# A change to a kernel

A Trainium2 kernel in Tile. Each change is traced through the code before it is run; then its result is given, and at the end why.

## The inputs

From the reference program:

~~~python
D_MODEL = 2048
BATCH = 1
SEQ = 512
DEPTH = 1
GDN_HEADS = 8
GDN_HEAD_DIM = 128
GDN_CONV = 4
GDN_CHUNK = 64
GDN_QK = GDN_HEADS * GDN_HEAD_DIM
GDN_V = GDN_HEADS * GDN_HEAD_DIM
GDN_CONV_CH = 2 * GDN_QK + GDN_V
MLA_HEADS = 8
QK_NOPE = 128
QK_ROPE = 64
V_HEAD = 128
Q_LORA = 512
KV_LORA = 512
ROPE_THETA = 10000.0
Q_BLOCK = 128
MAX_POS_OFFSET = 1024
MIX_WIDTH = GDN_V + MLA_HEADS * V_HEAD
D_FF = ((8 * D_MODEL + 3 * 256 - 1) // (3 * 256)) * 256
EPS = 1e-6
IN_WIDTH = GDN_CONV_CH + GDN_V + 2 * GDN_HEADS + Q_LORA + KV_LORA + QK_ROPE
IN_SPLITS = (
    GDN_CONV_CH,
    GDN_CONV_CH + GDN_V,
    GDN_CONV_CH + GDN_V + GDN_HEADS,
    GDN_CONV_CH + GDN_V + 2 * GDN_HEADS,
    GDN_CONV_CH + GDN_V + 2 * GDN_HEADS + Q_LORA,
    GDN_CONV_CH + GDN_V + 2 * GDN_HEADS + Q_LORA + KV_LORA,
)
kernel_name = "hymba_gdn_mla_swiglu_layer"
_drawn_inputs = setup_inputs
def setup_inputs(seed: int = 0) -> dict:
    key = jax.random.key(seed)
    ks = jax.random.split(key, 20)
    L = DEPTH
    f32 = jnp.float32
    def nrm(k, shape, fan_in):
        return jax.random.normal(k, shape, f32) * fan_in ** -0.5
    def gain(k, shape):
        return 1.0 + 0.02 * jax.random.normal(k, shape, f32)
    x = jax.random.normal(ks[0], (BATCH, SEQ, D_MODEL), f32)
    offsets = jax.random.randint(ks[1], (BATCH, 1), 0, MAX_POS_OFFSET, dtype=jnp.int32)
    positions = offsets + jnp.arange(SEQ, dtype=jnp.int32)[None, :]
    attn_norm_w = gain(ks[2], (L, D_MODEL))
    w_in = nrm(ks[3], (L, D_MODEL, IN_WIDTH), D_MODEL)
    conv_w = nrm(ks[4], (L, GDN_CONV, GDN_CONV_CH), GDN_CONV)
    a_log = jnp.log(jax.random.uniform(ks[5], (L, GDN_HEADS), f32, 1.0, 16.0))
    dt = jnp.exp(jax.random.uniform(ks[6], (L, GDN_HEADS), f32, math.log(1e-3), math.log(1e-1)))
    dt_bias = dt + jnp.log(-jnp.expm1(-dt))
    gdn_norm_w = gain(ks[7], (L, GDN_HEAD_DIM))
    q_norm_w = gain(ks[8], (L, Q_LORA))
    w_uq = nrm(ks[9], (L, Q_LORA, MLA_HEADS * (QK_NOPE + QK_ROPE)), Q_LORA)
    kv_norm_w = gain(ks[10], (L, KV_LORA))
    w_ukv = nrm(ks[11], (L, KV_LORA, MLA_HEADS * (QK_NOPE + V_HEAD)), KV_LORA)
    mla_out_norm_w = gain(ks[12], (L, V_HEAD))
    w_out = nrm(ks[13], (L, MIX_WIDTH, D_MODEL), MIX_WIDTH)
    ffn_norm_w = gain(ks[14], (L, D_MODEL))
    w_gate = nrm(ks[15], (L, D_MODEL, D_FF), D_MODEL)
    w_up = nrm(ks[16], (L, D_MODEL, D_FF), D_MODEL)
    w_down = nrm(ks[17], (L, D_FF, D_MODEL), D_FF)
    final_norm_w = gain(ks[18], (D_MODEL,))
    return {"x": x, "positions": positions, "attn_norm_w": attn_norm_w, "w_in": w_in,
            "conv_w": conv_w, "a_log": a_log, "dt_bias": dt_bias, "gdn_norm_w": gdn_norm_w,
            "q_norm_w": q_norm_w, "w_uq": w_uq, "kv_norm_w": kv_norm_w, "w_ukv": w_ukv,
            "mla_out_norm_w": mla_out_norm_w, "w_out": w_out, "ffn_norm_w": ffn_norm_w,
            "w_gate": w_gate, "w_up": w_up, "w_down": w_down, "final_norm_w": final_norm_w}
def setup_inputs(seed=0):
    import zlib
    import numpy as np
    out = dict(_drawn_inputs(seed))
    spreads = {}
    factors = {'gdn_norm_w': 7.977,
     'q_norm_w': 5.173,
     'kv_norm_w': 3.342,
     'mla_out_norm_w': 5.109,
     'ffn_norm_w': 4.606,
     'final_norm_w': 2.835}
    for name, (base, spread) in spreads.items():
        noise = np.random.default_rng([zlib.crc32(name.encode()), seed]).standard_normal(out[name].shape)
        drawn = base * np.exp(spread * noise) if base else spread * noise
        out[name] = __import__('jax').numpy.asarray(drawn.astype(out[name].dtype))
    for name, factor in factors.items():
        out[name] = (out[name] * factor).astype(out[name].dtype)
    return out
~~~

## The kernel

This version passes the check below. Parts that the changes do not touch are left out, as marked.

~~~python
import math
from contextlib import ExitStack
import numpy as np
import concourse.bass as bass
import concourse.tile as tile
from concourse import mybir
from concourse._compat import with_exitstack
F32 = mybir.dt.float32
F32R = mybir.dt.float32r
I32 = mybir.dt.int32
AF = mybir.ActivationFunctionType
ALU = mybir.AluOpType
AX = mybir.AxisListType
PSUM = bass.MemoryType.PSUM
P = 128
S = 512
D = 2048
NT = S // P
KD = D // P
NH = 8
DFF = 5632
NFF = DFF // P
EPS = 1e-6
ROPE_THETA = 10000.0
IN_W = 5200
BA0 = 4096
CQ0 = 4112
CKV0 = 4624
KR0 = 5136
SCALE = 192.0 ** -0.5
ORDER = "0pp0p1pppp01p1"
LAST = "0pp0pp011pppppp1"
BASE = 16
NB = P // BASE
LEVELS = (16, 32, 64)
NEG = -1.0e30
C_UP, C_ONE, C_CAUS = (i * P for i in range(3))
C_LV = 3 * P
C_FREQ = C_LV + len(LEVELS) * P
C_SGN = C_FREQ + 1
C_BLK = C_SGN + 1
C_ROW = C_BLK + NB
C_N = C_ROW + BASE
TWO_PI = 2.0 * math.pi
def _pieces():
    out, rest = [], TWO_PI
    for k in range(3):
        e = math.floor(math.log2(rest))
        q = 2.0 ** (e - 8)
        c = math.floor(rest / q) * q
        out.append(c)
        rest -= c
    out.append(float(np.float32(rest)))
    return out
PI_PARTS = _pieces()
def _constants():
    c = np.zeros((P, C_N), np.float32)
    r = np.arange(P)
    c[:, C_UP:C_UP + P] = r[:, None] <= r[None, :]
    c[:, C_ONE:C_ONE + P] = 1.0
    c[:, C_CAUS:C_CAUS + P] = np.where(r[None, :] <= r[:, None], 0.0, NEG)
    c[:, C_BLK:C_BLK + NB] = r[:, None] // BASE == np.arange(NB)[None, :]
    c[:, C_ROW:C_ROW + BASE] = r[:, None] % BASE == np.arange(BASE)[None, :]
    for i, b in enumerate(LEVELS):
        blk = r // b
        m = (blk[:, None] % 2 == 0) & (blk[None, :] == blk[:, None] + 1)
        c[:, C_LV + i * P:C_LV + (i + 1) * P] = m
    half = 32
    inv = np.float32(ROPE_THETA) ** (-np.arange(half, dtype=np.float32) / np.float32(half))
    c[:, C_FREQ] = inv.astype(np.float32)[r % half]
    c[:, C_SGN] = np.where(r % 64 < 32, 1.0, -1.0)
    return c
@with_exitstack
def layer_kernel(ctx: ExitStack, tc: tile.TileContext, x, positions, w_in, a_log, dt_bias, w_uq, w_ukv,
                 w_out, w_gate, w_up, w_down, final_norm_w, first, consts, out):
    nc = tc.nc
    const = ctx.enter_context(tc.tile_pool(name="const", bufs=1))
    wp = ctx.enter_context(tc.tile_pool(name="wp", bufs=3))
    ps = {}
    ps_stack = ctx.enter_context(ExitStack())
    def banks(**tags):
        ps_stack.close()
        ps.clear()
        for tag, n in tags.items():
            ps[tag] = ps_stack.enter_context(tc.tile_pool(name="ps_" + tag, bufs=n, space=PSUM, reuse_waits="tile"))
    def pbank(tag):
        return ps[tag].tile([P, S], F32, name=tag, tag=tag)
    def acc():
        return pbank("acc")
    def bank():
        return pbank("bank")
    banks(acc=4, bank=4)
    def load_w(src, k, n, dst=None):
        raw = wp.tile([P, 1024], F32, name="raw", tag="raw", bufs=2)
        if dst is None:
            hi = wp.tile([P, 1024], F32R, name="whi", tag="whi")
            lo = wp.tile([P, 1024], F32R, name="wlo", tag="wlo")
        else:
            hi, lo = dst
        v = raw[:, :k * n].rearrange("p (k n) -> p k n", k=k)
        off = 0
        for part in (src if isinstance(src, list) else [src]):
            if len(part.shape) == 4:
                w = part.shape[2] * part.shape[3]
                v4 = v[:, :, off:off + w].rearrange("p k (a n) -> p k a n", a=part.shape[2])
                for j in range(k):
                    nc.sync.dma_start(v4[:, j], part[:, j])
            else:
                w = part.shape[2]
                nc.sync.dma_start(v[:, :, off:off + w], part)
            off += w
        nc.scalar.copy(hi[:, :k * n], raw[:, :k * n])
        nc.vector.tensor_tensor(out=lo[:, :k * n], in0=raw[:, :k * n],
                                in1=hi[:, :k * n].bitcast(F32), op=ALU.subtract)
        return (hi[:, :k * n].rearrange("p (k n) -> p k n", k=k),
                lo[:, :k * n].rearrange("p (k n) -> p k n", k=k))
    def mm3(ps, lh, ll, rh, rl, start, stop):
        nc.tensor.matmul(ps, lhsT=lh, rhs=rh, start=start, stop=False)
        nc.tensor.matmul(ps, lhsT=lh, rhs=rl, start=False, stop=False)
        nc.tensor.matmul(ps, lhsT=ll, rhs=rh, start=False, stop=stop)
    def mm(ps, l, r, start=True, stop=True):
        nc.tensor.matmul(ps, lhsT=l, rhs=r, start=start, stop=stop)
    cst = const.tile([P, C_N], F32, name="cst")
    fst = const.tile([P, P], F32, name="fst")
    hn = const.tile([P, 4, NH], F32, name="hn")
    vec = const.tile([P, 2, P], F32, name="vec")
    rbc = const.tile([P, S], F32, name="rbc")
    nhalf = const.tile([P, 8], F32, name="nhalf")
    ident = fst
    upper = cst[:, C_UP:C_UP + P]
    ones = cst[:, C_ONE:C_ONE + P]
    causal = cst[:, C_CAUS:C_CAUS + P]
    def over_tiles(ap):
        return ap.rearrange("p (o c) -> p o c", o=1).broadcast_to([P, NT, P])
    def rsq(out_ap, in_ap):
        nc.gpsimd.tensor_tensor(out=out_ap, in0=in_ap, in1=nhalf[:, :in_ap.shape[1]], op=ALU.pow)
    w_in_v = w_in.rearrange("(k p) n -> p k n", p=P)
    w_uq_v = w_uq.rearrange("(k p) (h c) -> p k h c", p=P, c=192)
    w_ukv_v = w_ukv.rearrange("(k p) (h c) -> p k h c", p=P, c=256)
    w_out_v = w_out.rearrange("(k p) n -> p k n", p=P)
    wg_v = w_gate.rearrange("(k p) n -> p k n", p=P)
    wu_v = w_up.rearrange("(k p) n -> p k n", p=P)
    wd_v = w_down.rearrange("(k p) n -> p k n", p=P)
    left = ExitStack()
    ctx.enter_context(left)
    right = ExitStack()
    ctx.enter_context(right)
    def pool(stack, name, bufs=1, side=None):
        return stack.enter_context(tc.tile_pool(name=name, bufs=bufs, side=side, reuse_waits="tile"))
    pool(right, "edge", side="right").tile([P, 32], F32, name="edge")
    hT_stack = right.enter_context(ExitStack())
    hpool = pool(hT_stack, "hT", side="right")
    hh = hpool.tile([P, KD, S], F32R, name="hh")
    hl = hpool.tile([P, KD, S], F32R, name="hl")
    xv = x.rearrange("(t p) d -> p t d", p=P)
    ssx = const.tile([P, NT, 4], F32, name="ssx")
    st4 = const.tile([P, 8], F32, name="st4")
    rstd = const.tile([P, NT], F32, name="rstd")
# ... lines 159 to 161 left out
    rows = xp.tile([P, 2, P], F32, name="rows", tag="rows", bufs=1)
    nc.sync.dma_start(rows, first[:, 1:3, :])
    nc.sync.dma_start(fst, first[:, 0, :])
    nc.scalar.dma_start(hn[:, 0, :], a_log.rearrange("(o h) -> o h", o=1).broadcast_to([P, NH]))
    nc.scalar.dma_start(hn[:, 1, :], dt_bias.rearrange("(o h) -> o h", o=1).broadcast_to([P, NH]))
    nc.vector.memset(nhalf, -0.5)
    xc = [xp.tile([P, NT, S], F32, name="xc", tag="xc") for _ in range(4)]
    for c in range(4):
        for o, n in ((0, 256), (256, 256)) if c == 0 else ((0, S),):
            nc.sync.dma_start(xc[c][:, :, o:o + n], xv[:, :, c * S + o:c * S + o + n])
        if c < 3:
            pre.append(load_w(w_in_v[:, 4 * c:4 * c + 4, 0:256], 4, 256))
    nc.sync.dma_start(cst, consts)
    vp = bank()
    nc.tensor.transpose(vp[:, P:P + 42], rows[0:42, 1, :], ident[0:42, 0:42])
    nc.vector.tensor_copy(vec[:, 1, 0:42], vp[:, P:P + 42])
    for k in range(KD):
        c, dk = divmod(k, 4)
        tp = bank()
        for t4 in range(NT):
            nc.tensor.transpose(tp[:, t4 * P:(t4 + 1) * P], xc[c][:, t4, dk * P:(dk + 1) * P], ident)
        wk = vec[:, 1, k:k + 1]
        nc.scalar.mul(hh[:, k, :], tp, wk)
        nc.vector.scalar_tensor_tensor(out=hl[:, k, :], in0=tp, scalar=wk,
                                       in1=hh[:, k, :].bitcast(F32), op0=ALU.mult, op1=ALU.subtract)
    vp = bank()
    nc.tensor.transpose(vp[:, 0:96], rows[0:96, 0, :], ident[0:96, 0:96])
    nc.vector.tensor_copy(vec[:, 0, 0:96], vp[:, 0:96])
    for c in range(4):
        for t4 in range(NT):
            jx = xp.tile([P, S], F32, name="jx", tag="jx", bufs=1)
            nc.scalar.activation(jx, xc[c][:, t4, :], AF.Square, accum_out=ssx[:, t4, c:c + 1])
    nc.vector.tensor_reduce(out=st4[:, 0:4], in_=ssx, op=ALU.add, axis=AX.X)
    nc.vector.tensor_scalar(out=st4[:, 0:4], in0=st4[:, 0:4], scalar1=1.0 / D, scalar2=EPS,
                            op0=ALU.mult, op1=ALU.add)
    rsq(rstd, st4[:, 0:4])
    def rows_of(pl_, col, dst, tag, bufs=1):
        dg = pl_.tile([P, NT, P], F32, name="dg", tag=tag, bufs=bufs)
        rp = bank()
        for t4 in range(NT):
            nc.vector.tensor_scalar(out=dg[:, t4, :], in0=ident, scalar1=col[:, t4:t4 + 1], scalar2=None,
                                    op0=ALU.mult)
            mm(rp[:, t4 * P:(t4 + 1) * P], ones, dg[:, t4, :])
        if dst is not None:
            nc.vector.tensor_copy(dst, rp)
        return rp
    rows_of(xp, rstd, rbc, "dg")
    rstd2 = const.tile([P, NT], F32, name="rstd2")
    nc.vector.tensor_tensor(out=rstd2, in0=rstd, in1=rstd, op=ALU.mult)
    xin.close()
# ... lines 212 to 218 left out
    mixg = pool(mix_stack, "mixg").tile([P, NH, S], F32, name="mixg")
    mla_left = left.enter_context(ExitStack())
    cp = pool(mla_left, "cp")
    cqh = cp.tile([P, NT, S], F32R, name="cqh")
    cql = cp.tile([P, NT, S], F32R, name="cql")
    cosT = cp.tile([P, S], F32, name="cosT")
    sinT = cp.tile([P, S], F32, name="sinT")
    kr = [cp.tile([P, S], F32R, name=f"kr{f}") for f in range(2)]
    gd_stack = left.enter_context(ExitStack())
    gd = pool(gd_stack, "gd", bufs=2)
    dram = gd_stack.enter_context(tc.tile_pool(name="dram", bufs=2, space=bass.MemoryType.DRAM))
    def t4view(ap):
        return ap.rearrange("p (t c) -> p t c", t=NT)
    def split(dst_h, dst_l, src, w=None):
        if w is None:
            nc.scalar.copy(dst_h, src)
            nc.vector.tensor_tensor(out=dst_l, in0=src, in1=dst_h.bitcast(F32), op=ALU.subtract)
        else:
            nc.scalar.mul(dst_h, src, w)
            nc.vector.scalar_tensor_tensor(out=dst_l, in0=src, scalar=w, in1=dst_h.bitcast(F32),
                                           op0=ALU.mult, op1=ALU.subtract)
    def rotate(src, his, los, t1, t2):
        nc.vector.tensor_tensor(out=t1, in0=src, in1=cosT, op=ALU.mult)
        for b in range(4):
            o, i = slice(b * 32, b * 32 + 32), slice((b ^ 1) * 32, (b ^ 1) * 32 + 32)
            nc.vector.tensor_tensor(out=t2[o], in0=src[i], in1=sinT[i], op=ALU.mult)
        nc.gpsimd.tensor_tensor(out=t1, in0=t1, in1=t2, op=ALU.add)
        for f in range(2):
            split(his[f], los[f], t1[64 * f:64 * f + 64])
    def row(name, bufs=2):
        return gd.tile([P, S], F32, name="s_" + name, tag=name, bufs=bufs)
    ba = const.tile([P, NT, 16], F32, name="ba")
    def narrow():
        a = acc()
        for kk in range(2):
            ks = slice(8 * kk, 8 * kk + 8)
            wh, wl = load_w([w_in_v[:, ks, KR0:KR0 + 64], w_in_v[:, ks, BA0:BA0 + 16]], 8, 80)
            for j in range(8):
                k = 8 * kk + j
                mm3(a[0:80, :], wh[:, j, :], wl[:, j, :], hh[:, k, :], hl[:, k, :], k == 0, k == KD - 1)
        n80 = row("es")
        nc.vector.tensor_tensor(out=n80[0:80], in0=a[0:80, :], in1=rbc[0:80], op=ALU.mult)
        tp = bank()
        for t4 in range(NT):
            nc.tensor.transpose(tp[:, t4 * P:t4 * P + 80], n80[0:80, t4 * P:(t4 + 1) * P], ident[0:80, 0:80])
        nc.vector.tensor_copy(ba, t4view(tp)[:, :, 64:80])
        krd = row("R")
        nc.scalar.copy(krd[0:64], n80[0:64])
        nc.scalar.copy(krd[64:128], n80[0:64])
        return krd
    sc = const.tile([P, 10, NT, NH], F32, name="sc")
    ea, tt_, ab, e_, z_, pl, beta, g_, gc, dec = (sc[:, i] for i in range(10))
    egc = const.tile([P, NT, NH], F32, name="egc")
    egl = const.tile([P, NT, NH], F32, name="egl")
    def perhead(row):
        return hn[:, row:row + 1, :].broadcast_to([P, NT, NH])
    gT = gd.tile([40, S], F32R, name="gT", tag="gT", bufs=1)
    sel = const.tile([40, NH], F32R, name="sel")
    def gates():
# ... lines 278 to 296 left out
        nc.vector.scalar_tensor_tensor(out=g_, in0=pl, scalar=-1.0, in1=perhead(2), op0=ALU.mult, op1=ALU.mult)
        gp = bank()
        gf = g_.rearrange("p t h -> p (t h)")
        n32 = NT * NH
        mm(gp[:, 0:n32], upper, gf)
        mm(gp[:, n32:2 * n32], ones, gf)
        gps = gp[:, 0:n32].rearrange("p (t h) -> p t h", t=NT)
        glp = gp[:, n32:2 * n32].rearrange("p (t h) -> p t h", t=NT)
        nc.vector.tensor_copy(gc, gps)
        nc.scalar.activation(egc, gc, AF.Exp)
        nc.scalar.activation(egl, glp, AF.Exp)
        nc.vector.tensor_tensor(out=dec, in0=glp, in1=gc, op=ALU.subtract)
        nc.scalar.activation(dec, dec, AF.Exp)
        tg = bank()
        for t4 in range(NT):
            nc.tensor.transpose(tg[0:8, t4 * P:(t4 + 1) * P], gc[:, t4, :], ident)
        nc.vector.memset(gT.bitcast(I32), 0)
        nc.scalar.copy(gT[0:8], tg[0:8, :])
        nc.vector.tensor_tensor(out=gT[32:40], in0=tg[0:8, :], in1=gT[0:8].bitcast(F32), op=ALU.subtract)
        nc.vector.tensor_copy(sel, ident[0:40, 0:8])
        nc.vector.tensor_copy(sel[32:40], ident[32:40, 32:40])
    def rotary_tables():
        pos = gd.tile([P, S], I32, name="pos", tag="kbe", bufs=1)
        nc.scalar.dma_start(pos, positions.broadcast_to([P, S]))
        ang = row("kdec", 1)
        nq = row("vb", 1)
        nq_h = row("qe", 1)
        nc.vector.tensor_copy(ang, pos)
        nc.vector.tensor_scalar(out=ang, in0=ang, scalar1=cst[:, C_FREQ:C_FREQ + 1], scalar2=None, op0=ALU.mult)
        m1 = 1.5 * 2.0 ** 23
        m2 = 1.5 * 2.0 ** 34
        nc.vector.tensor_scalar(out=nq, in0=ang, scalar1=1.0 / TWO_PI, scalar2=m1, op0=ALU.mult, op1=ALU.add)
        nc.vector.tensor_scalar(out=nq, in0=nq, scalar1=m1, scalar2=None, op0=ALU.subtract)
        nc.vector.tensor_scalar(out=nq_h, in0=nq, scalar1=m2, scalar2=None, op0=ALU.add)
        nc.vector.tensor_scalar(out=nq_h, in0=nq_h, scalar1=m2, scalar2=None, op0=ALU.subtract)
        nc.vector.tensor_tensor(out=nq, in0=nq, in1=nq_h, op=ALU.subtract)
        for cpart in PI_PARTS:
            for part in (nq_h, nq):
# ... lines 335 to 339 left out
        nc.vector.tensor_scalar(out=cosT, in0=cosT, scalar1=-2.0, scalar2=1.0, op0=ALU.mult, op1=ALU.add)
        nc.vector.tensor_scalar(out=sinT, in0=sinT, scalar1=cst[:, C_SGN:C_SGN + 1], scalar2=None, op0=ALU.mult)
    heads = {}
    def project(hp, pre=()):
        heads[hp] = [{"kq": gd.tile([P, 2, S], F32, name="kq", tag="kq")} for _ in range(2)]
        for part in range(4):
            accs = [acc() for _ in range(2)]
            c0 = part * 1024 + hp * 256
            for kk in range(4):
                if part == 0 and kk < len(pre):
                    wh, wl = pre[kk]
                else:
                    wh, wl = load_w(w_in_v[:, 4 * kk:4 * kk + 4, c0:c0 + 256], 4, 256)
                for f in range(2):
# ... lines 354 to 359 left out
            for f in range(2):
                hd = heads[hp][f]
                if part == 3:
                    zt = gd.tile([P, S], F32, name="zt", tag="zt")
# ... lines 364 to 368 left out
                u = gd.tile([P, S + 4], F32, name="u", tag="u", bufs=1)
                y = gd.tile([P, S], F32, name="y", tag="y", bufs=1)
# ... lines 371 to 378 left out
                if part == 2:
                    vt = gd.tile([P, S], F32, name="vt", tag="vt", bufs=3)
                    nc.scalar.activation(vt, y, AF.Silu)
                    hd["v"] = vt
                else:
                    nc.scalar.activation(hd["kq"][:, 1 - part, :], y, AF.Silu)
            yield
    def delta(h):
        hd = heads[h // 2][h % 2]
        kT, qT, vT = hd["kq"][:, 0, :], hd["kq"][:, 1, :], hd["v"]
        def sq(name, bufs=2):
            return gd.tile([P, NT, P], F32, name=name, tag=name, bufs=bufs)
        def small(name, n=NT):
            return gd.tile([P, n], F32, name=name, tag=name)
        junk = gd.tile([P, P], F32, name="junk", tag="junk", bufs=1)
        def transposed(src):
            tp = bank()
            for t4 in range(NT):
                nc.tensor.transpose(tp[:, t4 * P:(t4 + 1) * P], src[:, t4 * P:(t4 + 1) * P], ident)
            return t4view(tp)
        ssk, rk, rk2, s1, s2, s3, ssq = (small(n) for n in ("ssk", "rk", "rk2", "s1", "s2", "s3", "ssq"))
        ktm = transposed(kT)
        for t4 in range(NT):
# ... lines 402 to 404 left out
        nc.vector.tensor_tensor(out=s1, in0=beta[:, :, h], in1=rk2, op=ALU.mult)
        gr = bank()
        mm(gr, sel[:, h:h + 1].broadcast_to([40, P]), gT)
        es, bm = sq("es"), sq("bm", 1)
        nc.vector.tensor_tensor(out=es, in0=t4view(gr), in1=gc[:, :, h:h + 1].broadcast_to([P, NT, P]),
                                op=ALU.subtract)
        nc.scalar.activation(es, es, AF.Abs)
        nc.scalar.activation(es, es, AF.Exp, scale=-1.0)
        qe = gd.tile([P, S], F32, name="qe", tag="qe", bufs=1)
        nc.scalar.activation(qe, gr, AF.Exp)
        for tp in range(2):
            kk = bank()
            kv = kk.rearrange("p (t a c) -> p t a c", t=2, a=2)
            for j in range(2):
                sl = slice((2 * tp + j) * P, (2 * tp + j + 1) * P)
                mm(kv[:, j], kT[:, sl], hd["kq"][:, :, sl])
            for j in range(2):
                t4 = 2 * tp + j
                nc.vector.scalar_tensor_tensor(out=bm[:, t4, :], in0=kv[:, j, 0, :], scalar=s1[:, t4:t4 + 1],
                                               in1=es[:, t4, :], op0=ALU.mult, op1=ALU.mult)
            nc.vector.tensor_tensor(out=es[:, 2 * tp:2 * tp + 2, :], in0=kv[:, :, 1, :],
                                    in1=es[:, 2 * tp:2 * tp + 2, :], op=ALU.mult)
        T, R, Y = sq("T", 1), sq("R"), sq("Y", 1)
        blk = cst[:, C_BLK:C_BLK + NB].rearrange("p (o n q) -> p o n q", o=1, q=1)
        dd = gd.tile([P, NT, BASE], F32, name="dd", tag="dd", bufs=1)
        dr = dram.tile([P, NT * BASE], F32, name="dr", tag="dr")
        rep_ = gd.tile([P, BASE, NT, BASE], F32, name="rep", tag="rep", bufs=1)
        xs = gd.tile([P, BASE, NT], F32, name="xs", tag="xs", bufs=1)
        xt = gd.tile([P, BASE, NT], F32, name="xt", tag="xt", bufs=1)
        nc.vector.tensor_tensor(out=Y.rearrange("p t (n c) -> p t n c", c=BASE),
                                in0=bm.rearrange("p t (n c) -> p t n c", c=BASE),
                                in1=blk.broadcast_to([P, NT, NB, BASE]), op=ALU.mult)
        nc.vector.tensor_reduce(out=dd, in_=Y.rearrange("p t (n c) -> p t c n", c=BASE), op=ALU.add, axis=AX.X)
        nc.scalar.dma_start(dr, dd.rearrange("p t c -> p (t c)"))
        nc.scalar.dma_start(rep_.rearrange("p r t c -> p (r t c)"),
                            dr.rearrange("(n o r) q -> n o (r q)", n=NB, o=1).broadcast_to([NB, BASE, BASE * NT * BASE]))
        nc.gpsimd.tensor_copy(xs, cst[:, C_ROW:C_ROW + BASE].rearrange("p (r o) -> p r o", o=1)
                              .broadcast_to([P, BASE, NT]))
        for c in range(BASE - 1):
            n = BASE - 1 - c
            nc.vector.tensor_tensor(out=xt[:, c + 1:], in0=rep_[:, c + 1:, :, c],
                                    in1=xs[:, c:c + 1, :].broadcast_to([P, n, NT]), op=ALU.mult)
            nc.vector.tensor_tensor(out=xs[:, c + 1:], in0=xs[:, c + 1:], in1=xt[:, c + 1:], op=ALU.subtract)
        nc.vector.tensor_tensor(out=R.rearrange("p t (n c) -> p t n c", c=BASE),
                                in0=xs.rearrange("p r (t o) -> p t o r", o=1).broadcast_to([P, NT, NB, BASE]),
                                in1=blk.broadcast_to([P, NT, NB, BASE]), op=ALU.mult)
        def flip(src, dst):
            fp = bank()
            for t4 in range(NT):
                nc.tensor.transpose(fp[:, t4 * P:(t4 + 1) * P], src[:, t4, :], ident)
            nc.scalar.copy(dst, t4view(fp))
        def cols(ap):
            return ap.rearrange("p (t o) -> p t o", o=1).broadcast_to([P, NT, P])
        rsq(rk, ssk)
        nc.vector.scalar_tensor_tensor(out=s3, in0=s1, scalar=-1.0, in1=egc[:, :, h], op0=ALU.mult, op1=ALU.mult)
        nc.vector.tensor_tensor(out=s2, in0=beta[:, :, h], in1=rk, op=ALU.mult)
        kbe, kdec, vb = sq("kbe", 1), sq("kdec", 1), sq("vb", 1)
        nc.vector.tensor_tensor(out=kbe, in0=ktm, in1=cols(s3), op=ALU.mult)
        for t4 in range(NT):
            nc.scalar.mul(kdec[:, t4, :], ktm[:, t4, :], dec[:, t4, h:h + 1])
        vtm = transposed(vT)
        nc.vector.tensor_tensor(out=vb, in0=vtm, in1=cols(s2), op=ALU.mult)
        qtm = transposed(qT)
        for t4 in range(NT):
            nc.scalar.activation(junk, qtm[:, t4, :], AF.Square, accum_out=ssq[:, t4:t4 + 1])
        nc.gpsimd.tensor_tensor(out=qe, in0=qT, in1=qe, op=ALU.mult)
        nc.gpsimd.tensor_tensor(out=es, in0=es, in1=over_tiles(upper), op=ALU.mult)
        yield
        flip(R, T)
        for i, b in enumerate(LEVELS):
            zp = bank()
            for t4 in range(NT):
                mm(zp[:, t4 * P:(t4 + 1) * P], bm[:, t4, :], R[:, t4, :])
            nc.vector.tensor_tensor(out=Y, in0=t4view(zp),
                                    in1=over_tiles(cst[:, C_LV + i * P:C_LV + (i + 1) * P]), op=ALU.mult)
            dp = bank()
            for t4 in range(NT):
                mm(dp[:, t4 * P:(t4 + 1) * P], T[:, t4, :], Y[:, t4, :])
            odd = R.rearrange("p t c -> p (t c)").rearrange("p (n w b) -> p n w b", w=2, b=b)[:, :, 1, :]
            dodd = dp.rearrange("p (n w b) -> p n w b", w=2, b=b)[:, :, 1, :]
            nc.vector.tensor_tensor(out=odd, in0=odd, in1=dodd, op=ALU.subtract)
            if b != LEVELS[-1]:
                flip(R, T)
        wT = gd.tile([P, S], F32, name="wT", tag="vt", bufs=3)
        w_ps = bank()
        for t4 in range(NT):
            mm(w_ps[:, t4 * P:(t4 + 1) * P], kbe[:, t4, :], R[:, t4, :])
        nc.scalar.copy(wT, w_ps)
        op = bank()
        st = None
        for t4 in range(NT):
            sl = slice(t4 * P, (t4 + 1) * P)
            sp = bank()
            mm(sp[:, 0:P], R[:, t4, :], vb[:, t4, :], True, st is None)
            if st is not None:
                mm(sp[:, 0:P], wT[:, sl], st, False, True)
            vn = gd.tile([P, P], F32, name="vn", tag="vn")
            nc.vector.tensor_copy(vn, sp[:, 0:P])
            if st is not None:
                mm(op[:, sl], qe[:, sl], st, True, False)
            mm(op[:, sl], es[:, t4, :], vn, st is None, True)
            if t4 < NT - 1:
                mm(sp[:, P:2 * P], kdec[:, t4, :], vn)
                s_new = gd.tile([P, P], F32, name="st", tag="st")
                if st is None:
                    nc.vector.tensor_copy(s_new, sp[:, P:2 * P])
                else:
                    nc.vector.scalar_tensor_tensor(out=s_new, in0=st, scalar=egl[:, t4, h:h + 1],
                                                   in1=sp[:, P:2 * P], op0=ALU.mult, op1=ALU.add)
                st = s_new
        sso, f = small("sso"), small("f")
        for t4 in range(NT):
            nc.scalar.activation(junk, op[:, t4 * P:(t4 + 1) * P], AF.Square, accum_out=sso[:, t4:t4 + 1])
        nc.vector.tensor_scalar(out=ssq, in0=ssq, scalar1=EPS, scalar2=EPS * P, op0=ALU.add, op1=ALU.mult)
        nc.vector.scalar_tensor_tensor(out=sso, in0=sso, scalar=1.0 / P, in1=ssq, op0=ALU.mult, op1=ALU.add)
        rsq(f, sso)
        on = sq("kbe", 1)
        for t4 in range(NT):
            nc.vector.tensor_scalar(out=on[:, t4, :], in0=op[:, t4 * P:(t4 + 1) * P], scalar1=f[:, t4:t4 + 1],
                                    scalar2=None, op0=ALU.mult)
        yield
        mp = bank()
        for t4 in range(NT):
            nc.tensor.transpose(mp[:, t4 * P:(t4 + 1) * P], on[:, t4, :], ident)
        nc.vector.scalar_tensor_tensor(out=mixg[:, h, :], in0=mp, scalar=gw, in1=hd["z"], op0=ALU.mult, op1=ALU.mult)
        yield
    def latent(c0, accs):
        for pr in range(2):
            a2 = [acc() for _ in range(2)]
# ... lines 534 to 545 left out
    def normed(accs, w4, h_, l_, direct):
        lat = gd.tile([P, NT, S], F32, name="lat", tag="lat", bufs=1)
        lf = [lat[:, f, :] for f in range(NT)]
        ss = gd.tile([P, S], F32, name="ssl", tag="y", bufs=1)
        for f in range(NT):
            src = accs[f]
            if not direct:
                src = lf[f]
                nc.vector.tensor_copy(src, accs[f])
            if f == 0:
                nc.scalar.activation(ss, src, AF.Square)
            else:
                s2 = gd.tile([P, S + 4], F32, name="s2l", tag="u", bufs=1)
                nc.scalar.activation(s2[:, :S], src, AF.Square)
                nc.vector.tensor_tensor(out=ss, in0=ss, in1=s2[:, :S], op=ALU.add)
        sp = bank()
        for t4 in range(NT):
            mm(sp[:, t4 * P:(t4 + 1) * P], ss[:, t4 * P:(t4 + 1) * P], ones)
        col = gd.tile([P, 8], F32, name="col", tag="col")
        nc.vector.tensor_tensor(out=col[:, 4:8], in0=t4view(sp)[:, :, 0], in1=rstd2, op=ALU.mult)
        nc.vector.tensor_scalar(out=col[:, 4:8], in0=col[:, 4:8], scalar1=1.0 / S, scalar2=EPS,
                                op0=ALU.mult, op1=ALU.add)
        rsq(col[:, 0:4], col[:, 4:8])
        nc.vector.tensor_tensor(out=col[:, 0:4], in0=col[:, 0:4], in1=rstd, op=ALU.mult)
        rows_of(gd, col, ss, "Y")
        for f in range(NT):
            src = accs[f] if direct else lf[f]
            nc.vector.scalar_tensor_tensor(out=lf[f], in0=src, scalar=w4[:, f:f + 1], in1=ss,
                                           op0=ALU.mult, op1=ALU.mult)
            split(h_[:, f, :], l_[:, f, :], lf[f])
    cq_ps, ckv_ps = [], []
    def dense():
        for hp in range(NH // 2):
            yield from project(hp, () if hp else pre)
        yield from latent(CQ0, cq_ps)
        normed(cq_ps, qw, cqh, cql, False)
        yield from latent(CKV0, ckv_ps)
# ... lines 583 to 587 left out
    rotary_tables()
    rotate(krd, [kr[1][0:64], kr[0][64:128]], [kr[0][0:64], kr[1][64:128]], row("es"), row("R"))
    for hp in range(NH // 2):
        d0, d1 = delta(2 * hp), delta(2 * hp + 1)
        for g in ORDER if hp < NH // 2 - 1 else LAST:
            next({"0": d0, "1": d1, "p": fill}[g], None)
    hT_stack.close()
    banks(op=1, score=3, acc=2, bank=2)
    x2 = pool(right, "x2", side="right").tile([P, NT, D], F32, name="x2")
    mla_right = right.enter_context(ExitStack())
    ckp = pool(mla_right, "ckv", side="right")
    ckh = ckp.tile([P, NT, S], F32R, name="ckh")
    ckl = ckp.tile([P, NT, S], F32R, name="ckl")
# ... lines 601 to 603 left out
    def mix_group(slot):
        return tuple(mgp[slot].tile([P, 4, S], F32R, name=f"mg{n}", tag=f"mg{n}") for n in "hl")
    def gdn_group(g):
        mh, ml = mix_group("b")
        for h in range(4):
            split(mh[:, h, :], ml[:, h, :], mixg[:, 4 * g + h, :])
        return mh, ml
    def out_part(k0, mg, c, jo=None):
        cs = slice(c * S, (c + 1) * S)
        ws = [load_w(w_out_v[:, k0 + 2 * kk:k0 + 2 * kk + 2, cs], 2, S) for kk in range(2)]
        for t4 in range(NT):
            sl = slice(t4 * P, (t4 + 1) * P)
            a = acc()
            for k in range(4):
                wh, wl = ws[k // 2]
                mm3(a, mg[0][:, k, sl], mg[1][:, k, sl], wh[:, k % 2, :], wl[:, k % 2, :], k == 0, k == 3)
            nc.vector.tensor_tensor(out=x2[:, t4, cs], in0=a, in1=x2[:, t4, cs], op=ALU.add)
            if jo is not None:
                nc.scalar.activation(jo, x2[:, t4, cs], AF.Square, accum_out=ssx[:, t4, c:c + 1])
# ... lines 623 to 627 left out
    out_part(0, mg_g, 0)
    def proj_lat(src, part, n_out):
        wh, wl = load_w(src, NT, 128 * n_out)
        res = []
        for f in range(n_out):
            a = acc()
            fs = slice(f * P, (f + 1) * P)
            for k in range(NT):
                mm3(a, wh[:, k, fs], wl[:, k, fs], part[0][:, k, :], part[1][:, k, :], k == 0, k == NT - 1)
            res.append(a)
        return res
    def q_pair(hp):
        hs = slice(2 * hp, 2 * hp + 2)
        qn = []
        for a in proj_lat(w_uq_v[:, :, hs, 0:128], (cqh, cql), 2):
            th = mp_.tile([P, S], F32R, name="qnh", tag="qnh")
            tl = mp_.tile([P, S], F32R, name="qnl", tag="qnl")
# ... lines 645 to 647 left out
        qr = [mp_.tile([P, S], F32R, name="qr", tag="qr") for _ in range(2)]
        rotate(a, [qr[0][0:64], qr[1][64:128]], [qr[0][64:128], qr[1][0:64]],
               mp_.tile([P, S], F32, name="t1", tag="t1", bufs=1), mp_.tile([P, S], F32, name="t2", tag="t2", bufs=1))
        return qn, qr
    def k_pair(hp):
        kn = []
        for a in proj_lat(w_ukv_v[:, :, 2 * hp:2 * hp + 2, 0:128], (ckh, ckl), 2):
            th = mp_.tile([P, S], F32R, name="knh", tag="knh")
            tl = mp_.tile([P, S], F32R, name="knl", tag="knl")
            split(th, tl, a)
            kn.append((th, tl))
        return kn
    def v_pair(hp):
        wh, wl = load_w(w_ukv_v[:, :, 2 * hp:2 * hp + 2, 128:256], NT, 256)
        v = mp_.tile([P, NT, 256], F32, name="v", tag="v")
        for tp in range(2):
            a = acc()
            for j in range(2):
                t4 = 2 * tp + j
                sl = slice(t4 * P, (t4 + 1) * P)
                for k in range(NT):
                    mm3(a[:, j * 256:(j + 1) * 256], ckh[:, k, sl], ckl[:, k, sl], wh[:, k, :], wl[:, k, :],
                        k == 0, k == NT - 1)
            nc.scalar.copy(v[:, 2 * tp:2 * tp + 2, :].rearrange("p t c -> p (t c)"), a)
        return v
    def attend(h, qn, qr, kn, v, mg):
        rows = slice(64 * (h % 2), 64 * (h % 2) + 64)
        same, other = kr[h % 2], kr[1 - h % 2]
        nm, ssum, sso, f = (mp_.tile([P, NT], F32, name=n, tag=n) for n in ("nmx", "ssum", "sso", "fo"))
        op = pbank("op")
        for i in range(NT):
# ... lines 679 to 681 left out
            seq = [(qn[0][:, qs], kn[0][:, :n]), (qn[0][:, qs], kn[1][:, :n]), (qn[1][:, qs], kn[0][:, :n]),
                   (qr[:, qs], same[:, :n]), (qr[rows, qs], other[rows, :n])]
            for j, (l, r) in enumerate(seq):
                mm(sp[:, :n], l, r, j == 0, j == len(seq) - 1)
            n = (i + 1) * P
            nc.vector.tensor_tensor(out=sp[:, qs], in0=sp[:, qs], in1=causal, op=ALU.add)
            nc.vector.tensor_reduce(out=nm[:, i:i + 1], in_=sp[:, :n], op=ALU.max, axis=AX.X)
            nc.vector.tensor_scalar(out=nm[:, i:i + 1], in0=nm[:, i:i + 1], scalar1=-SCALE, scalar2=None, op0=ALU.mult)
            pr = mp_.tile([P, S], F32, name="pr", tag="pr")
            nc.scalar.activation(pr[:, :n], sp[:, :n], AF.Exp, bias=nm[:, i:i + 1], scale=SCALE,
                                 accum_out=ssum[:, i:i + 1])
            pp = bank()
            for j in range(i + 1):
                nc.tensor.transpose(pp[:, j * P:(j + 1) * P], pr[:, j * P:(j + 1) * P], ident)
            pt = mp_.tile([P, S], F32, name="pt", tag="pt")
            nc.vector.tensor_copy(pt[:, :n], pp[:, :n])
            for j in range(i + 1):
                mm(op[:, qs], pt[:, j * P:(j + 1) * P], v[:, j, (h % 2) * P:(h % 2 + 1) * P], j == 0, j == i)
        junk = mp_.tile([P, P], F32, name="junk2", tag="junk2", bufs=1)
        for t4 in range(NT):
# ... lines 702 to 706 left out
        on = mp_.tile([P, NT, P], F32, name="on", tag="on", bufs=1)
        for t4 in range(NT):
            nc.vector.tensor_scalar(out=on[:, t4, :], in0=op[:, t4 * P:(t4 + 1) * P], scalar1=f[:, t4:t4 + 1],
                                    scalar2=None, op0=ALU.mult)
        yield
        tp = bank()
        for t4 in range(NT):
            nc.tensor.transpose(tp[:, t4 * P:(t4 + 1) * P], on[:, t4, :], ident)
        split(mg[0][:, h % 4, :], mg[1][:, h % 4, :], tp, mw)
        yield
    mg_a = mix_group("a")
    for hp in range(NH // 2):
        qp, kn, v = q_pair(hp), k_pair(hp), v_pair(hp)
        if hp == 2:
            mg_b = mix_group("b")
        a0, a1 = (attend(2 * hp + f, qp[0][f], qp[1][f], kn[f], v, mg_a if hp < 2 else mg_b) for f in range(2))
        if hp < 2:
            if hp:
                mg_g = gdn_group(hp)
            parts = [(4 * hp, mg_g, c) for c in range(hp == 0, 4)]
        else:
            parts = [(8, mg_a, c) for c in range(2 * hp - 4, 2 * hp - 2)]
        next(a0)
# ... lines 730 to 739 left out
    fh = fpool.tile([P, KD, S], F32R, name="fh")
    fl = fpool.tile([P, KD, S], F32R, name="fl")
    jo = fpool.tile([P, S], F32, name="jo")
    def x2_split(c):
        for k in range(4 * c, 4 * c + 4):
            tp = bank()
            for t4 in range(NT):
                nc.tensor.transpose(tp[:, t4 * P:(t4 + 1) * P], x2[:, t4, k * P:(k + 1) * P], ident)
            split(fh[:, k, :], fl[:, k, :], tp, fw[:, k:k + 1])
# ... lines 749 to 754 left out
    fin = ap_.tile([P, D], F32, name="fin", bufs=1)
    nc.scalar.dma_start(fin, final_norm_w.rearrange("(o d) -> o d", o=1).broadcast_to([P, D]))
    def x2_rstd():
        nc.vector.tensor_reduce(out=st4[:, 0:4], in_=ssx, op=ALU.add, axis=AX.X)
        nc.vector.tensor_scalar(out=st4[:, 0:4], in0=st4[:, 0:4], scalar1=1.0 / D, scalar2=EPS,
                                op0=ALU.mult, op1=ALU.add)
        rsq(rstd, st4[:, 0:4])
        rows_of(ap_, rstd, rbc, "dg")
    NG = NFF // 4
    def gate_up(g):
        ah = ap_.tile([P, 4, S], F32R, name="ah", tag="ah")
        al = ap_.tile([P, 4, S], F32R, name="al", tag="al")
        for pr in range(2):
            c0 = g * S + pr * 256
            gs = []
            for w_v in (wg_v, wu_v):
# ... lines 771 to 781 left out
                for f in range(2):
                    if w_v is wg_v:
                        s = ap_.tile([P, S], F32, name="sg", tag="sg", bufs=4)
# ... lines 785 to 792 left out
    def down(g, ah, al):
        for c in range(4):
            cs = slice(c * S, (c + 1) * S)
            ws = [load_w(wd_v[:, 4 * g + 2 * kk:4 * g + 2 * kk + 2, cs], 2, S) for kk in range(2)]
            for t4 in range(NT):
                sl = slice(t4 * P, (t4 + 1) * P)
                a = bank()
                for k in range(4):
                    wh, wl = ws[k // 2]
                    mm3(a, ah[:, k, sl], al[:, k, sl], wh[:, k % 2, :], wl[:, k % 2, :], k == 0, k == 3)
                nc.vector.scalar_tensor_tensor(out=x2[:, t4, cs], in0=a, scalar=rstd[:, t4:t4 + 1],
                                               in1=x2[:, t4, cs], op0=ALU.mult, op1=ALU.add)
# ... lines 805 to 818 left out
    for t4 in range(NT):
        sl = slice(t4 * P, (t4 + 1) * P)
        s1 = ap_.tile([P, 2], F32, name="s1f", tag="s1f")
        ys = []
        for c in range(4):
# ... lines 824 to 830 left out
            jf = ap_.tile([P, S], F32, name="jf", tag="jf", bufs=1)
            nc.scalar.activation(jf, x2[:, t4, cs], AF.Square, accum_out=ssx[:, t4, c:c + 1])
            y = ap_.tile([P, S], F32, name="yf", tag="sg", bufs=4)
# ... lines 834 to 845 left out
_INS = ["x", "positions", "w_in", "a_log", "dt_bias", "w_uq", "w_ukv", "w_out", "w_gate", "w_up", "w_down"]
_NORMS = ["attn_norm_w", "ffn_norm_w", "q_norm_w", "kv_norm_w", "gdn_norm_w", "mla_out_norm_w"]
def _first(inputs):
    f = np.zeros((P, 3, P), np.float32)
    f[:, 0, :] = np.eye(P)
    f[0:96, 1, :] = np.asarray(inputs["conv_w"])[0].reshape(96, P)
    f[0:42, 2, :] = np.concatenate([np.asarray(inputs[n])[0].reshape(-1, P) for n in _NORMS])
    return f
def kernel(**inputs):
# ... lines 855 to 862 left out
    args = [nc.dram_tensor(n, a.shape, mybir.dt.from_np(a.dtype), kind="ExternalInput").ap()
            for n, a in arrays.items()]
    args.append(nc.dram_tensor("out_0", (S, D), F32, kind="ExternalOutput").ap())
# ... lines 866 to 870 left out
~~~

## The check

Each version is built for the chip and then run in the instruction-level simulator with its race detector on. The run must end, and the outputs must be finite and agree with the reference within bounds. A version can fail by a data race, a semaphore race, a deadlock, NaN or inf, wrong values, a read of memory that it has not written, or a refusal by the build. The simulator fills memory that was never written with NaN and refuses most reads of bytes that still belong to an earlier tile. Tile gives a tile its slot at its first write; tiles of one tag take their slots in the order in which the code first writes them, while other ready work may be reordered; a deadlock over slots is found when the kernel is built.

## Change 1, to the kernel above

~~~diff
--- before.py
+++ after.py
@@ -28,15 +28,16 @@
 CKV0 = 4624
 KR0 = 5136
 SCALE = 192.0 ** -0.5
-ORDER = "0pp0p1pppp01p1"
-LAST = "0pp0pp011pppppp1"
+ORDER = "0ppp0p1ppp01p1"
+LAST = "0ppp0p1ppp01ppp1"
 BASE = 16
 NB = P // BASE
 LEVELS = (16, 32, 64)
 NEG = -1.0e30
+HALF = P // 2
 C_UP, C_ONE, C_CAUS = (i * P for i in range(3))
 C_LV = 3 * P
-C_FREQ = C_LV + len(LEVELS) * P
+C_FREQ = C_LV + (len(LEVELS) - 1) * HALF
 C_SGN = C_FREQ + 1
 C_BLK = C_SGN + 1
 C_ROW = C_BLK + NB
@@ -61,10 +62,10 @@
     c[:, C_CAUS:C_CAUS + P] = np.where(r[None, :] <= r[:, None], 0.0, NEG)
     c[:, C_BLK:C_BLK + NB] = r[:, None] // BASE == np.arange(NB)[None, :]
     c[:, C_ROW:C_ROW + BASE] = r[:, None] % BASE == np.arange(BASE)[None, :]
-    for i, b in enumerate(LEVELS):
+    for i, b in enumerate(LEVELS[:-1]):
         blk = r // b
         m = (blk[:, None] % 2 == 0) & (blk[None, :] == blk[:, None] + 1)
-        c[:, C_LV + i * P:C_LV + (i + 1) * P] = m
+        c[:, C_LV + i * HALF:C_LV + (i + 1) * HALF] = m[:, blk % 2 == 1]
     half = 32
     inv = np.float32(ROPE_THETA) ** (-np.arange(half, dtype=np.float32) / np.float32(half))
     c[:, C_FREQ] = inv.astype(np.float32)[r % half]
@@ -131,7 +132,7 @@
     ones = cst[:, C_ONE:C_ONE + P]
     causal = cst[:, C_CAUS:C_CAUS + P]
     def over_tiles(ap):
-        return ap.rearrange("p (o c) -> p o c", o=1).broadcast_to([P, NT, P])
+        return ap.rearrange("p (o c) -> p o c", o=1).broadcast_to([P, NT, ap.shape[1]])
     def rsq(out_ap, in_ap):
         nc.gpsimd.tensor_tensor(out=out_ap, in0=in_ap, in1=nhalf[:, :in_ap.shape[1]], op=ALU.pow)
     w_in_v = w_in.rearrange("(k p) n -> p k n", p=P)
@@ -195,8 +196,9 @@
     nc.vector.tensor_scalar(out=st4[:, 0:4], in0=st4[:, 0:4], scalar1=1.0 / D, scalar2=EPS,
                             op0=ALU.mult, op1=ALU.add)
     rsq(rstd, st4[:, 0:4])
-    def rows_of(pl_, col, dst, tag, bufs=1):
-        dg = pl_.tile([P, NT, P], F32, name="dg", tag=tag, bufs=bufs)
+    def rows_of(pl_, col, dst, tag, bufs=1, spare=0):
+        dg = pl_.tile([P, S + spare], F32, name="dg", tag=tag, bufs=bufs)
+        dg = dg[:, 0:S].rearrange("p (t c) -> p t c", t=NT)
         rp = bank()
         for t4 in range(NT):
             nc.vector.tensor_scalar(out=dg[:, t4, :], in0=ident, scalar1=col[:, t4:t4 + 1], scalar2=None,
@@ -448,11 +450,6 @@
         nc.vector.tensor_tensor(out=R.rearrange("p t (n c) -> p t n c", c=BASE),
                                 in0=xs.rearrange("p r (t o) -> p t o r", o=1).broadcast_to([P, NT, NB, BASE]),
                                 in1=blk.broadcast_to([P, NT, NB, BASE]), op=ALU.mult)
-        def flip(src, dst):
-            fp = bank()
-            for t4 in range(NT):
-                nc.tensor.transpose(fp[:, t4 * P:(t4 + 1) * P], src[:, t4, :], ident)
-            nc.scalar.copy(dst, t4view(fp))
         def cols(ap):
             return ap.rearrange("p (t o) -> p t o", o=1).broadcast_to([P, NT, P])
         rsq(rk, ssk)
@@ -470,21 +467,28 @@
         nc.gpsimd.tensor_tensor(out=qe, in0=qT, in1=qe, op=ALU.mult)
         nc.gpsimd.tensor_tensor(out=es, in0=es, in1=over_tiles(upper), op=ALU.mult)
         yield
-        flip(R, T)
         for i, b in enumerate(LEVELS):
-            zp = bank()
+            k = HALF if b == HALF else P
+            fp, zp = bank(), bank()
             for t4 in range(NT):
-                mm(zp[:, t4 * P:(t4 + 1) * P], bm[:, t4, :], R[:, t4, :])
-            nc.vector.tensor_tensor(out=Y, in0=t4view(zp),
-                                    in1=over_tiles(cst[:, C_LV + i * P:C_LV + (i + 1) * P]), op=ALU.mult)
+                nc.tensor.transpose(fp[0:k, t4 * k:(t4 + 1) * k], R[0:k, t4, 0:k], ident[0:k, 0:k])
+            nc.scalar.copy(T[0:k, :, 0:k], fp[0:k, 0:NT * k].rearrange("p (t c) -> p t c", t=NT))
+            odd = R.rearrange("p t (n w b) -> p t n w b", w=2, b=b)[:, :, :, 1, :]
+            for t4 in range(NT):
+                mm(zp[0:k, t4 * HALF:(t4 + 1) * HALF], bm[:, t4, 0:k], odd[:, t4])
+            yh = Y[0:k, :, 0:HALF]
+            zv = zp[0:k, 0:NT * HALF].rearrange("p (t c) -> p t c", t=NT)
+            if k == HALF:
+                nc.vector.tensor_copy(yh, zv)
+            else:
+                nc.vector.tensor_tensor(out=yh, in0=zv, op=ALU.mult,
+                                        in1=over_tiles(cst[:, C_LV + i * HALF:C_LV + (i + 1) * HALF]))
             dp = bank()
             for t4 in range(NT):
-                mm(dp[:, t4 * P:(t4 + 1) * P], T[:, t4, :], Y[:, t4, :])
-            odd = R.rearrange("p t c -> p (t c)").rearrange("p (n w b) -> p n w b", w=2, b=b)[:, :, 1, :]
-            dodd = dp.rearrange("p (n w b) -> p n w b", w=2, b=b)[:, :, 1, :]
-            nc.vector.tensor_tensor(out=odd, in0=odd, in1=dodd, op=ALU.subtract)
-            if b != LEVELS[-1]:
-                flip(R, T)
+                mm(dp[0:k, t4 * HALF:(t4 + 1) * HALF], T[0:k, t4, 0:k], yh[:, t4, :])
+            flat = R[0:k].rearrange("p t c -> p (t c)").rearrange("p (n w b) -> p n w b", w=2, b=b)[:, :, 1, :]
+            nc.vector.tensor_tensor(out=flat, in0=flat, op=ALU.subtract,
+                                    in1=dp[0:k, 0:NT * HALF].rearrange("p (n b) -> p n b", b=b))
         wT = gd.tile([P, S], F32, name="wT", tag="vt", bufs=3)
         w_ps = bank()
         for t4 in range(NT):
@@ -518,7 +522,7 @@
         nc.vector.tensor_scalar(out=ssq, in0=ssq, scalar1=EPS, scalar2=EPS * P, op0=ALU.add, op1=ALU.mult)
         nc.vector.scalar_tensor_tensor(out=sso, in0=sso, scalar=1.0 / P, in1=ssq, op0=ALU.mult, op1=ALU.add)
         rsq(f, sso)
-        on = sq("kbe", 1)
+        on = es
         for t4 in range(NT):
             nc.vector.tensor_scalar(out=on[:, t4, :], in0=op[:, t4 * P:(t4 + 1) * P], scalar1=f[:, t4:t4 + 1],
                                     scalar2=None, op0=ALU.mult)
@@ -567,7 +571,7 @@
                                 op0=ALU.mult, op1=ALU.add)
         rsq(col[:, 0:4], col[:, 4:8])
         nc.vector.tensor_tensor(out=col[:, 0:4], in0=col[:, 0:4], in1=rstd, op=ALU.mult)
-        rows_of(gd, col, ss, "Y")
+        rows_of(gd, col, ss, "u", spare=4)
         for f in range(NT):
             src = accs[f] if direct else lf[f]
             nc.vector.scalar_tensor_tensor(out=lf[f], in0=src, scalar=w4[:, f:f + 1], in1=ss,
~~~

### Trace

1. The hunks, in order.
 - `ORDER` and `LAST` are re-sequenced; `HALF = 64` is added; `C_FREQ` moves from column 768 to 512, and the columns after it follow.
 - `_constants` stores two masks of 64 columns instead of three of 128.
 - `over_tiles` broadcasts to `ap.shape[1]` columns.
 - `rows_of` allocates `[P, S + spare]` and views its first 512 columns as `[P, 4, 128]`.
 - `flip` goes. The level loop now makes banks `fp`, `zp`, `dp` and touches T, Y, R in part.
 - `on` becomes `es` instead of a second tile of tag `kbe`.
 - `normed` calls `rows_of` with tag `u` and spare 4 instead of tag `Y`.

2. Schedule strings. `delta` has three printed yields, after preparation, after the scan and after `mixg`. The old ORDER has three 0s, three 1s and 8 p; the new one has 3, 3, 8. LAST has 3, 3, 10 before and after. So every generator is advanced equally often. In both new strings the head-1 preparation comes after the second 0. Single-buffered `bm`, `qe`, `kbe`, `kdec`, `vb`, `T` and `Y` of head 1 are therefore first written after the code of head 0 that last reads them.

3. Can the later "1" make a slot cycle with `project`? `project(hp+1)` writes `kq` (2 slots) while head 1 has yet to read its own. Its write waits for head 1's preparation, holding the single `y`, perhaps `u`, and `acc` banks. Head 1's preparation and head 0's second stage use `bank`, `es`, `bm`, `vt` and other tags, none of them `y`, `u` or `acc`. Tag `vt` has three slots: two `v` tiles and `wT` of head 0. Seven p precede "01" in both ORDER strings, so `wT` of head 1 keeps its distance from the next `v` tiles. The exact yields inside `project` are partly left out. On the printed tags no cycle closes.

4. Constants. `C_LV` = 384, two masks end at 512 = `C_FREQ`. `blk % 2 == 1` selects 64 of 128 columns for b = 16 and b = 32, in ascending order, that is group n, then offset b. Every named column after `C_FREQ` is derived from it, and `cst` is `[P, C_N]`, so the load and the readers move together. Level 64 has no mask, and its branch `k == HALF` reads none.

5. Level b = 16, k = 128. `odd` is `[128, 4, 4, 16]`; `odd[:, t4]` holds 64 columns. `zp` at `t4*64` receives bmᵀ times the odd columns of R, filling columns 0 to 255 (1 KiB of one bank). The moving operand is three-dimensional and the output two-dimensional, both with 64 free elements; partitions come from dim 0 and later dims are element steps, which the Trainium skill's SBUF page permits. Whether the builder wants equal ranks is not stated; element counts agree.
 The mask multiplication keeps rows of the even block paired with each odd block. `dp` = TᵀY = R·Y, and the subtraction views R as `[128, 16, 16]` and `dp` as `[128, 16, 16]`. In each, four groups belong to each t4, so index 4·t4 + n names the same columns on both sides.

6. Level b = 32: `odd[:, t4]` is `[128, 2, 32]`, the flat views are `[128, 8, 32]`, again 256 columns. T was rebuilt from the updated R at the top of the loop, which replaces the old trailing `flip`. The transpose reads R after the previous subtraction, a true dependency that Tile tracks.

7. Level b = 64, k = 64. Does dropping the mask leave something wrong? `zp[0:64]` = (bmᵀ)[0:64, :]·R[:, 64:128]. Rows 0 to 63 of those columns of R are still zero: the block mask made them zero and levels 16 and 32 subtract only products of masked Y within 64-blocks. The sum is U12·R22, exactly the wanted block. bm is finite, since `es` is exp of a non-positive number there.
 T[0:64, :, 0:64] is R11ᵀ, from a 64×64 transpose with `ident[0:64, 0:64]`, so `dp[0:64]` = R11·U12·R22. Rows 64 to 127 of the old correction were zero, so writing only `R[0:k]` loses nothing.

8. Are bytes read before they are written? For k = 64, T, Y and fp are read only in the rows and columns just written: `fp[0:64, 0:256]`, `zp[0:64, 0:256]`, `T[0:64, t4, 0:64]`, `yh`. For k = 128 the T copy covers the whole tile. `dp` reads stop at column 256, all written by four matmuls of 64.

9. PSUM flags. Every transpose and matmul in `fp`, `zp` and `dp` is a complete group with start and stop. A later `first_mm` clears bits but not data, as the Trainium skill's PSUM page says, so earlier columns survive. Operands and outputs start at partition 0, so no second row-tile position arises.

10. Engine legality. The copy and mask product are VectorE reads of one PSUM input and SBUF writes in fp32; the subtraction takes SBUF and PSUM. The T copy is on ScalarE. GpSimd gets no new operand.

11. `on = es`. Could `on[:, 0, :]` overwrite a weight still to be read? The scan reads `es[:, t4, :]` in matmuls into `op`; the write to `on` reads `op` and overwrites `es`. Tile tracks both dependencies, and the same tile object carries them. `es` has two slots: head 0 holds one to its third stage, head 1 takes the other, and the next pair comes after both third stages in code. Removing the second `kbe` tile removes a wait and no data.

12. `rows_of` with tag `u`. In `normed`, the last `s2l` is consumed by the addition into `ss` before `dg` needs the single slot. `dg` is read by the `ones` matmuls and then ends; the result goes through `rp` into `ss`, of tag `y`. Sizes match at 516 columns, and `xp` and `ap_` callers keep 512. The `u` tiles of `project` precede the latent stage. This also takes `dg` off tag `Y`, which head 1 now holds across more p steps of LAST. Space does not grow: `cst` shrinks by 256 columns.

13. Weighing. No certain fault appears. The riskiest new access is the unmasked 64-level product with partial rows; `R[0:k]` and the zero upper half of the odd columns close it. Residual doubt is the matmul's mixed operand ranks and slot order around the left-out project lines. The forecast is a pass.

Verdict before the run: it passes the check (chance of passing: 85 in 100).

### Result

The version passed the check. It also gave the right result on a Trainium2 chip.

## Why change 1 passed

A near version deadlocked:

~~~text
DeadlockException: Deadlock detected!
Tile dg_4635 (needed by I-4637, InstTensorScalarPtr from kernel.py::203) is waiting for a slot of tag 'Y' of pool 'gd' (bufs=1); all of that tag's slots are held by Y_4417.
Tile ssl_5066 (needed by I-5067, InstActivation from kernel.py::559) is waiting for a slot of tag 'y' of pool 'gd' (bufs=1); all of that tag's slots are held by ssl_4610.
Tile s2l_5071 (needed by I-5072, InstActivation from kernel.py::562) is waiting for a slot of tag 'u' of pool 'gd' (bufs=1); all of that tag's slots are held by s2l_5068.
[cut]
~~~

From that version to this one:

~~~diff
--- before.py
+++ after.py
@@ -197,6 +197,7 @@
                             op0=ALU.mult, op1=ALU.add)
     rsq(rstd, st4[:, 0:4])
-    def rows_of(pl_, col, dst, tag, bufs=1):
-        dg = pl_.tile([P, NT, P], F32, name="dg", tag=tag, bufs=bufs)
+    def rows_of(pl_, col, dst, tag, bufs=1, spare=0):
+        dg = pl_.tile([P, S + spare], F32, name="dg", tag=tag, bufs=bufs)
+        dg = dg[:, 0:S].rearrange("p (t c) -> p t c", t=NT)
         rp = bank()
         for t4 in range(NT):
@@ -571,5 +572,5 @@
         rsq(col[:, 0:4], col[:, 4:8])
         nc.vector.tensor_tensor(out=col[:, 0:4], in0=col[:, 0:4], in1=rstd, op=ALU.mult)
-        rows_of(gd, col, ss, "Y")
+        rows_of(gd, col, ss, "u", spare=4)
         for f in range(NT):
             src = accs[f] if direct else lf[f]
~~~

The weakest place is the diagonal tile in `normed`, now placed by `rows_of(gd, col, ss, "u", spare=4)`. Tag `u` has one slot. Its previous tile is `s2l`, whose last reader, the addition into `ss`, stands earlier in `normed` with no yield between, so the slot frees without any later stage. `spare=4` makes 516 columns, the width of `u` and `s2l`.

The near version differs only here: `dg` had tag `Y`. Its message says `dg_4635` waits for `Y`, held by `Y_4417`. A head writes `Y` in its preparation and uses it again in the level loop after a yield. `LAST` now puts three p between head 1's preparation and that loop, where the old string had none ("11"); three p also follow the first 0, formerly two. If `normed` runs in such a window, the slot's release lies later in the code.

The likely cycle, since the message is cut: `rp` is a `bank` tile first written from `dg`, and the level loop's `fp` comes later in tag `bank`, so it cannot pass `rp`. The rule, from the task's checker statement, is that tiles of one tag are first written in code order. `ssl_5066` and `s2l_5071` come from a later `normed` call and are likely consequences.

The trace in hindsight. The forecast was right. Step 12 decided it: it shows the `u` slot freed by the addition into `ss`, and names `Y` as held across more p steps of `LAST` (recounted: none before, three now, for head 1). It does not spell out the cycle through `bank`, and step 3 tested only `project`, not `normed`, for a slot cycle. The recounts agree: 8 p and 10 p, seven p before "01", 768 to 512, 256 columns saved. Step 3 rested partly on left-out `project` lines, the distance of `wT` from the next `v` tiles included. The pass settles for the build the doubts of step 13, mixed operand ranks and slot order; the chip result also came out right.

To carry over. When a change re-orders interleaved generators that share single-slot tags, check for each borrowed tag whether the holder's last read lies behind a later yield, and whether that read needs a bank tile queued behind the borrower's own.
